# A change to a kernel

A Trainium2 kernel in raw Bass. Each change is traced through the code before it is run; then its result is given, and at the end why.

## The inputs

From the reference program:

~~~python
D_MODEL = 1024
BATCH = 1
SEQ = 1024
DEPTH = 1
HEAD_DIM = 64
D_A = D_MODEL // 4
D_B = 3 * D_MODEL // 8
D_C = 3 * D_MODEL // 8
D_MIX = D_A + D_B + D_C
N_HEADS_A = D_A // HEAD_DIM
N_BLOCKS_B = D_B // HEAD_DIM
N_HEADS_C = D_C // HEAD_DIM
CHUNK = 128
CONV_B = 4
LRU_C = 8.0
LORA_W = 64
LORA_A = 64
LORA_G = 128
D_FF = 2816
CONV_FF = 3
N_MOD = 6
EPS = 1e-6
LN_EPS = 1e-5
GN_EPS = 64e-5
P_A = 2 * D_A
P_B = 2 * D_B
P_C = 3 * D_C + LORA_W + LORA_A + LORA_G
P_IN = P_A + P_B + P_C
_first_inputs = first_inputs
_narrow_inputs = first_inputs
CHUNK_2 = 64
D_MIX_2 = D_MODEL
S5_WIDTH = D_MIX_2 // 2
S5_GROUP = 16
S5_GROUPS = S5_WIDTH // S5_GROUP
S5_STATE = 64
S5_DT_MIN = 0.001
S5_DT_MAX = 0.1
RET_WIDTH = D_MIX_2 - S5_WIDTH
RET_HEADS = 4
RET_DV = RET_WIDTH // RET_HEADS
RET_DK = RET_DV // 2
D_IN = S5_WIDTH + 2 * RET_HEADS * RET_DK + 2 * RET_WIDTH
CONV_W = 3
ROPE_BASE = 10000.0
DEEPNORM_ALPHA = (2.0 * DEPTH) ** 0.25
DEEPNORM_BETA = (8.0 * DEPTH) ** -0.25
def setup_inputs(seed=0):
    out = dict(first_inputs(seed))
    for name, value in second_inputs(seed + 1).items():
        if name != "x":
            out[name + "_2"] = value
    return out
def setup_inputs(seed=0):
    import zlib
    import numpy as np
    out = dict(_drawn_inputs(seed))
    spreads = {}
    factors = {'rwkv_k_k': 2.694, 's5_lambda_re_2': 3.237, 's5_glu_b_2': 8.0, 's5_out_gain_2': 4.303}
    for name, (base, spread) in spreads.items():
        noise = np.random.default_rng([zlib.crc32(name.encode()), seed]).standard_normal(out[name].shape)
        drawn = base * np.exp(spread * noise) if base else spread * noise
        out[name] = __import__('jax').numpy.asarray(drawn.astype(out[name].dtype))
    for name, factor in factors.items():
        out[name] = (out[name] * factor).astype(out[name].dtype)
    return out
~~~

## The kernel

This version passes the check below. Parts that the changes do not touch are left out, as marked.

~~~python
from contextlib import ExitStack
import numpy as np
import concourse.bass as bass
from concourse import mybir
F32 = mybir.dt.float32
BF16 = mybir.dt.bfloat16
F32R = mybir.dt.float32r
I32 = mybir.dt.int32
ALU = mybir.AluOpType
ACT = mybir.ActivationFunctionType
P = 128
D = 1024
S = 1024
DT = D // P
FF = 2816
FT = FF // P
# ... lines 17 to 43 left out
for _name, _n in [("ident", 128), ("ones", 128), ("block_ones", 128), ("block_mean", 128), ("neg_m1", 128),
# ... lines 45 to 51 left out
def shape_constants():
    c = np.zeros((P, NCONST), np.float32)
    def put(name, a):
        at, n = CONST[name]
# ... lines 56 to 59 left out
    put("ones", 1.0)
# ... lines 61 to 84 left out
    half = 32
    freqs = np.float32(10000.0) ** (-np.arange(half, dtype=np.float32) / np.float32(half))
# ... lines 87 to 90 left out
    return {"const": c, "keep": keep, "ret": ret, "rope": rope, "n_row": n_row}
def build(nc, a):
    with ExitStack() as ctx:
        sems, counts = {}, {}
        def E(name):
            if name not in sems:
                sems[name] = ctx.enter_context(nc.semaphore(name))
            return sems[name]
# ... lines 99 to 125 left out
        def const(name):
            at, n = CONST[name]
            return cst[:, at:at + n]
        def small(at, n=1):
# ... lines 130 to 146 left out
        plan, place, ordinal = [], {}, {}
        n_by = {"act": 0, "dve": 0}
        def use(name, eng):
            n_by[eng] += 1
            place[name] = len(plan)
            ordinal[name] = n_by[eng]
# ... lines 153 to 227 left out
        def did(eng, ins, name):
            counts[name] = counts.get(name, 0) + 1
            ins.then_inc(E(name), 1)
            eng.wait_ge(E(name), counts[name])
            return counts[name]
        def filled(eng, name):
            eng.wait_ge(E("pt_filled"), place[name] + 1)
        def emptied(eng, ins, name, who):
            did(eng, ins, f"pt_emptied_{who}")
        def claim(pe, name):
            at = place[name] - 4
            if at >= 0:
                other, who = plan[at]
                pe.wait_ge(E(f"pt_emptied_{who}"), ordinal[other])
# ... lines 242 to 263 left out
        def token_rows(pe, name, ready, rows):
            claim(pe, name)
            pe.wait_ge(E(ready[0]), ready[1])
            for st in range(8):
                ins = pe.matmul(pt(name)[:, st * P:(st + 1) * P], rows(st), const("ident"), start=True, stop=True,
                                skip_group_check=True)
            ins.then_inc(E("pt_filled"), 1)
        def one_row(st):
            return small(RS + st).to_broadcast([P, P])
        def head_rows(pe, name, ready, at):
            claim(pe, name)
            pe.wait_ge(E(ready[0]), ready[1])
            for st in range(8):
                for h in range(2):
                    ins = pe.matmul(pt(name)[h * HD:(h + 1) * HD, st * P:(st + 1) * P],
                                    small(at + 2 * st + h).to_broadcast([P, HD]), const("ident"), start=True, stop=True,
# ... lines 280 to 340 left out
        def core_pool(pool):
# ... lines 342 to 344 left out
            pool.wait_ge(E("pt_emptied_dve"), ordinal["bon2"])
# ... lines 346 to 356 left out
        def core_act(act):
            act.wait_ge(E("core_zeroed"), 9)
            for c in range(NC):
                tt = slice(c * CH, (c + 1) * CH)
                for i in range(3):
                    q = 3 * c + i
                    act.wait_ge(E("transposed"), q + 1)
                    did(act, act.activation(w(CC[i])[:, 0:384], bank_x(i)[:, 0:384], ACT.Copy), "seq_major")
                    vdst = w(CC[i])[:, 512:768].rearrange("p (a n) -> p a n", n=64)[:, 0:4:3, :]
                    did(act, act.activation(vdst, bank_x(i)[:, 384:512].rearrange("p (a n) -> p a n", n=64), ACT.Copy),
                        "v_seq_major")
                for i in range(3):
                    act.wait_ge(E("mv_done"), 3 * c + i + 1)
                    did(act, act.activation(w(CC[i])[:, 384:512], bank_x(i)[:, 0:128], ACT.Copy), "mv_kept")
                for i in range(3):
                    act.wait_ge(E("zu_done"), 3 * c + i + 1)
                    for h in range(2):
                        dst = w(CD[i])[:, h * 256:h * 256 + 256].rearrange("p (x n) -> p x n", x=2)[:, :, h * 64:h * 64 + 64]
                        did(act, act.activation(dst, bank_t(i)[:, h * P:h * P + P].rearrange("p (x n) -> p x n", x=2),
                                                ACT.Copy, scale=-1.0), "zu_kept")
                for i in range(3):
                    act.wait_ge(E("chunk_done"), 3 * c + i + 1)
                    did(act, act.activation(w(Z + i)[:, tt], bank_t(i)[:, 0:128], ACT.Copy), "o_kept")
        def core_dve(dve):
# ... lines 381 to 384 left out
            def rep(m):
                return m.unsqueeze(1).to_broadcast([P, 2, P])
            dve.wait_ge(E("core_zeroed"), 9)
            dve.wait_ge(E("keep_in"), 16)
            for c in range(NC):
# ... lines 390 to 396 left out
                for i in range(3):
                    t4 = inverse(i).rearrange("p (h x n) -> p h x n", h=2, x=2)
                    V_(dve.tensor_tensor(t4[:, :, 1, :], w(CA[i]).rearrange("p (h n) -> p h n", h=2)[:, :, 0:128],
                                         rep(const("neg_m1t")), ALU.mult))
                    dve.wait_ge(E("l_done"), 3 * c + i + 1)
                    V_(dve.tensor_tensor(t4[:, :, 0, :], heads(bank_t(i)[:, 0:256], P), rep(const("neg_m1")), ALU.mult))
                    flat = inverse(i).rearrange("p (x n) -> p x n", x=4)
                    V_(dve.tensor_tensor(flat, flat, const("ident").unsqueeze(1).to_broadcast([P, 4, P]), ALU.add),
                       "inverse_ready")
                for n, b in enumerate(LEVELS):
                    for i in range(3):
                        dve.wait_ge(E("x_done"), (c * 6 + n) * 3 + i + 1)
                        V_(dve.tensor_tensor(heads(xbuf(i), P), heads(bank_x(i)[:, 0:256], P), rep(const(f"level{b}")),
# ... lines 410 to 420 left out
                for i in range(3):
                    dve.wait_ge(E("rg_done"), 3 * c + i + 1)
                    V_(dve.tensor_tensor(rbuf(i), bank_x(i)[:, 0:128], w(RR + i)[:, tt], ALU.add), "r_ready")
                    V_(dve.tensor_tensor(gbuf(i), bank_x(i)[:, 128:256], const("block_ones"), ALU.mult), "g_ready")
                for i in range(3):
                    dve.wait_ge(E("chunk_done"), 3 * c + i + 1)
                    V_(dve.scalar_tensor_tensor(state(i), bank_x(i)[:, 0:128], small(PEND + 8 * i + c),
                                                const("block_ones"), ALU.mult, ALU.mult), "state_new")
        def core_pe(pe):
            pe.wait_ge(E("pt_emptied_dve"), ordinal["o2"])
            pe.wait_ge(E("core_zeroed"), 9)
            for c in range(NC):
                tt = slice(c * CH, (c + 1) * CH)
                for i in range(3):
                    if c > 0:
                        pe.wait_ge(E("state_new"), 3 * (c - 1) + i + 1)
                    for x, s in enumerate((Z + i, B + i, KK + i, VV + i)):
                        ins = pe.transpose(bank_x(i)[:, x * P:x * P + P], w(s)[:, tt], const("ident"))
# ... lines 439 to 497 left out
                for i in range(3):
# ... lines 499 to 512 left out
                    pe.matmul(n, const("ident"), s_scaled(i), start=False, stop=True,
# ... lines 514 to 516 left out
        def after_core_sp(sp):
            for m in range(8):
# ... lines 519 to 529 left out
                if m == 4:
                    sp.wait_ge(E("pt_emptied_dve"), ordinal["bon2"])
# ... lines 532 to 556 left out
        def after_core_pe(pe):
            for i in range(3):
                stats_matmuls(pe, f"gm{i}", Z + i, 1, const("block_mean"), None)
            wout_pe(pe, 3, (0, 1))
            for i in range(3):
                pe.wait_ge(E("gn_squares"), i + 1)
                token_sums(pe, f"gv{i}", w(RR + i), heads_of(), 2)
            wout_pe(pe, 4, (0, 1))
            wout_pe(pe, 5, (0, 1))
            for i in range(3):
                head_rows(pe, f"gb{i}", ("gn_sqrt", i + 1), GNS + 16 * i)
            wout_pe(pe, 6, (0, 1))
            wout_pe(pe, 7, (0, 1))
            woc = EX[:, 0:3, :].rearrange("p a n -> p (a n)").rearrange("p (m n) -> p m n", m=8)
            for m in range(8):
                linear(pe, f"f{m}", lambda k, m=m: woc[:, m, k * P:(k + 1) * P], YC,
                       (lambda: pe.wait_ge(E("woc_in"), 128)) if m == 0 else None, ("y_c", 0) if m == 0 else None)
            pe.wait_ge(E("square_sums"), 7)
            token_sums(pe, "ss2", w(SQ2[0]), const("ones")[:, 0:1], 1)
            token_rows(pe, "rb2", ("rstd_sqrt", 2), one_row)
            ffn_pe(pe, 0)
            pe.wait_ge(E("ffn_added"), 16)
            pe.wait_ge(E("square_sums"), 14)
            token_sums(pe, "ssf", w(SQF[0]), const("ones")[:, 0:1], 1)
            token_rows(pe, "rbf", ("rstd_sqrt", 3), one_row)
        SQF = (8, 9, 10, 11, 12, 13, 14, 15)
        SQ2 = (24, 25, 26, 27, 28, 29, 18, 19)
        def rms_act(act, squares, wait_x, k_rstd):
            for k in range(8):
                act.wait_ge(E(wait_x[0]), wait_x[1] + k + 1)
                did(act, act.activation(w(squares[k]), w(X + k), ACT.Square), "squares")
            rstd_act(act, k_rstd)
        def rstd_act(act, n):
            act.wait_ge(E("rstd_recip"), n)
            did(act, act.activation(small(RS, 8), small(RS, 8), ACT.Sqrt), "rstd_sqrt")
        def rstd_dve(dve, name, scale, eps):
            filled(dve, name)
            did(dve, dve.tensor_scalar(small(RS, 8), pt(name)[:, 0:8], scale, eps, ALU.mult, ALU.add), "pt_emptied_dve")
            did(dve, dve.reciprocal(small(RS, 8), small(RS, 8)), "rstd_recip")
        def after_core_act(act):
            for i in range(3):
                act.wait_ge(E("pt_emptied_dve"), ordinal[f"gm{i}"])
                did(act, act.activation(w(RR + i), w(Z + i), ACT.Square), "gn_squares")
# ... lines 600 to 605 stand in the diff
                    act.wait_ge(E("h_scaled"), 7 + k + 1)
                else:
                    act.wait_ge(E("pt_emptied_dve"), ordinal["rb2"])
                did(act, act.activation(hi(H + k), w(SQ2[k]), ACT.Identity, bias=small(MOD + 24 + k)), "rhs_hi")
            ffn_act(act, 0, "ffn_conv_w", "ffn_conv_b")
            rms_act(act, SQF, ("ffn_added", 8), 3)
        def after_core_dve(dve):
            def V_(ins, name="dve_step"):
                return did(dve, ins, name)
            for i in range(3):
                dve.wait_ge(E("o_kept"), 3 * (NC - 1) + i + 1)
                filled(dve, f"gm{i}")
                V_(dve.tensor_tensor(w(Z + i), w(Z + i), pt(f"gm{i}")[:, :], ALU.subtract), "pt_emptied_dve")
            wout_dve(dve, 3)
            for i in range(3):
                filled(dve, f"gv{i}")
                V_(dve.tensor_scalar(small(GNS + 16 * i, 16), pt(f"gv{i}")[:, 0:16], 1.0 / HD, GN_EPS, ALU.mult, ALU.add),
                   "pt_emptied_dve")
                V_(dve.reciprocal(small(GNS + 16 * i, 16), small(GNS + 16 * i, 16)), "gn_recip")
            wout_dve(dve, 4)
            wout_dve(dve, 5)
            for i in range(3):
                filled(dve, f"gb{i}")
                V_(dve.scalar_tensor_tensor(w(Z + i), w(Z + i), col("rwkv_ln_w", i), pt(f"gb{i}")[:, :], ALU.mult, ALU.mult),
                   "pt_emptied_dve")
                V_(dve.scalar_tensor_tensor(w(Z + i), w(Z + i), col("rwkv_ln_b", i), w(BV[i]), ALU.add, ALU.add))
                V_(dve.tensor_tensor(w(YC[i]), w(Z + i), w(GG[i]), ALU.mult), "y_c")
            wout_dve(dve, 6)
            wout_dve(dve, 7)
            for m in range(8):
                filled(dve, f"f{m}")
                V_(dve.scalar_tensor_tensor(w(X + m), pt(f"f{m}")[:, :], small(MOD + 16 + m), w(XP[m]), ALU.mult, ALU.add),
                   "pt_emptied_dve")
                add_square(dve, SQ2, 8, m - 1)
            add_square(dve, SQ2, 8, 7)
            rstd_dve(dve, "ss2", 1.0 / D, EPS)
            filled(dve, "rb2")
            for k in range(9):
                if k < 8:
                    V_(dve.scalar_tensor_tensor(w(SQ2[k]), w(X + k), small(G2 + k), pt("rb2")[:, :], ALU.mult, ALU.mult),
                       "h_scaled" if k < 7 else "pt_emptied_dve")
                if k > 0:
                    dve.wait_ge(E("rhs_hi"), 8 + k)
# ... lines 649 to 652 left out
            rstd_dve(dve, "ssf", 1.0 / D, EPS)
# ... lines 654 to 660 left out
                    V_(dve.tensor_tensor(lo(HLO, k - 1), w(X + k - 1), hi(H + k - 1).bitcast(F32), ALU.subtract), "rhs_split")
        def add_square(dve, squares, base, k):
            if k >= 1:
                dve.wait_ge(E("squares"), base + k + 1)
                did(dve, dve.tensor_tensor(w(squares[0]), w(squares[0]), w(squares[k]), ALU.add), "square_sums")
        X_ORDER = (0, 1, 4, 5, 2, 3, 6, 7)
        XSUM = (23, 38)
        XB = (X, H)
        def x_hi(t, k):
            return HR[:, k, :] if t == 0 else HR0[:, k, :]
        def add_x(dve, t, k):
            if k >= 1:
                acc = w(XSUM[t])
                did(dve, dve.tensor_tensor(acc, w(H) if k == 1 else acc, w(H + k), ALU.add), "x_sums")
        FH = FT // 2
        WCOLS = FH * P
        HIDTMP = 33
        def w_raw(n, cols):
            return W[:, WRAW:WRAW + 3, :].rearrange("p a n -> p (a n)")[:, (n % 2) * WCOLS:(n % 2) * WCOLS + cols]
        def w_hi(n, cols):
            return WR[:, :, :].rearrange("p a n -> p (a n)")[:, (n % 2) * WCOLS:(n % 2) * WCOLS + cols]
        def w_lo(n, cols):
            flat = M45[:, :, :].rearrange("p a n -> p (a n)").bitcast(BF16)
            return flat[:, (n % 2) * WCOLS:(n % 2) * WCOLS + cols]
        def hidden_lo(j):
            return M27[:, j // 2, :].bitcast(BF16)[:, (j % 2) * S:(j % 2) * S + S]
        JOBS = 2 * (2 * FH + 8)
        def ffn_sp(sp, t, up, down):
            n = 0
            for half in range(2):
                for j in range(FH):
                    for g in range(2):
                        if JOBS * t + n >= 2:
                            sp.wait_ge(E("ffn_w_split"), JOBS * t + n - 1)
                        sp.dma_start(w_raw(n, D), up[half * FH + j, :, g, :]).then_inc(E(f"ffn_w_in{n % 2}"), 16)
                        n += 1
                for m in range(8):
                    sp.wait_ge(E("ffn_w_split"), JOBS * t + n - 1)
                    sp.dma_start(w_raw(n, WCOLS), down[m, :, half * WCOLS:(half + 1) * WCOLS])\
                        .then_inc(E(f"ffn_w_in{n % 2}"), 16)
                    n += 1
        def ffn_pool(pool, t):
            n = 0
# ... lines 704 to 717 stand in the diff
        def ffn_pt(t, n):
            return PT[(FFN_PT[t] + n) % 4]
        def pt_released(at):
            t, half, i = at // JOBS, at % JOBS // (JOBS // 2), at % (JOBS // 2)
            if i < 2 * FH:
                return E("ffn_product" if i % 2 else "ffn_conv"), FT * t + FH * half + i // 2 + 1
            return E("ffn_added"), 16 * t + 8 * half + i - 2 * FH + 1
        def ffn_pe(pe, t):
            def claim_first(n):
                other, who = plan[FFN_PT[t] - 4 + n]
                pe.wait_ge(E(f"pt_emptied_{who}"), ordinal[other])
            def passes(out, n, cols, ks, x_hi, x_lo, first, last, wait=None):
                for k in ks:
                    if wait:
                        wait(k)
                    pe.matmul(out, w_hi(n, cols)[:, k * P:k * P + P], x_hi(k), start=first and k == ks[0], stop=False,
                              skip_group_check=True)
                for k in ks:
                    pe.matmul(out, top_half(w_hi(n, cols))[:, k * P:k * P + P], x_lo(k), start=False, stop=False,
                              skip_group_check=True)
                for k in ks:
                    ins = pe.matmul(out, w_lo(n, cols)[:, k * P:k * P + P], top_half(x_hi(k)), start=False,
                                    stop=last and k == ks[-1], skip_group_check=True)
                return ins
            n = 0
            for half in range(2):
                for j in range(FH):
                    for g in range(2):
                        at = JOBS * t + n
                        pe.wait_ge(E("ffn_w_split"), at + 1)
                        if n >= 4:
                            pe.wait_ge(*pt_released(at - 4))
                        else:
                            claim_first(n)
                        for h in range(2):
                            seq = slice(h * 512, h * 512 + 512)
                            early = half == 0 and j == 0 and g == 0 and h == 0
                            ins = passes(ffn_pt(t, n)[:, seq], n, D, range(8), lambda k: x_hi(t, k)[:, seq],
                                         lambda k: lo(HLO, k)[:, seq], True, True,
                                         (lambda k: pe.wait_ge(E("rhs_split"), 8 + 16 * t + k + 1)) if early else None)
                        ins.then_inc(E("ffn_w_used"), 1)
                        n += 1
                for m in range(8):
                    at = JOBS * t + n
                    pe.wait_ge(E("ffn_w_split"), at + 1)
                    pe.wait_ge(*pt_released(at - 4))
                    for ks in (range(FH - 1), (FH - 1,)):
                        for h in range(2):
                            seq = slice(h * 512, h * 512 + 512)
                            early = m == 0 and h == 0
                            ins = passes(ffn_pt(t, n)[:, seq], n, WCOLS, ks, lambda k: HH[:, k, seq],
                                         lambda k: hidden_lo(k)[:, seq], ks[0] == 0, ks[0] > 0,
                                         (lambda k: pe.wait_ge(E("ffn_hidden"), FT * t + FH * half + k + 1))
                                         if early else None)
                    ins.then_inc(E("ffn_w_used"), 1)
# ... lines 773 to 778 stand in the diff
                for j in range(FH):
                    f = half * FH + j
                    tmp = M27[:, HIDTMP - 27 + j % 2, :]
                    act.wait_ge(E("ffn_w_used"), up_job(t, half, j, 0) + 1)
                    if FT * t + f >= 2:
# ... lines 784 to 793 stand in the diff
                    f = half * FH + j
                    tmp = M27[:, HIDTMP - 27 + j % 2, :]
                    gate, val = ffn_pt(t, up_job(t, half, j, 0)), ffn_pt(t, up_job(t, half, j, 1))
                    dve.wait_ge(E("ffn_tap"), FT * t + f + 1)
                    did(dve, dve.scalar_tensor_tensor(tmp[:, 1:], gate[:, :S - 1], col(cw, FT + f), tmp[:, 1:],
                                                      ALU.mult, ALU.add), "ffn_conv1")
                    did(dve, dve.scalar_tensor_tensor(tmp[:, 2:], gate[:, :S - 2], col(cw, f), tmp[:, 2:],
                                                      ALU.mult, ALU.add), "ffn_conv")
                    dve.wait_ge(E("ffn_silu"), FT * t + f + 1)
                    dve.wait_ge(E("ffn_w_used"), up_job(t, half, j, 1) + 1)
                    did(dve, dve.tensor_tensor(tmp, tmp, val[:, :], ALU.mult), "ffn_product")
                    dve.wait_ge(E("ffn_hidden_hi"), FT * t + f + 1)
                    did(dve, dve.tensor_tensor(hidden_lo(j), tmp, HH[:, j, :].bitcast(F32), ALU.subtract), "ffn_hidden")
                for m in range(8):
                    n = JOBS * t + half * (2 * FH + 8) + 2 * FH + m
                    dve.wait_ge(E("ffn_w_used"), n + 1)
                    xm = w(XB[t] + m)
                    if t == 0:
                        ins = dve.scalar_tensor_tensor(xm, ffn_pt(t, n)[:, :], gain(m), xm, ALU.mult, ALU.add)
                    else:
                        ins = dve.scalar_tensor_tensor(xm, xm, alpha if half == 0 else 1.0, ffn_pt(t, n)[:, :],
                                                       ALU.mult, ALU.add)
                    did(dve, ins, "ffn_added")
                    if half == 1:
                        if t == 0:
                            add_square(dve, SQF, 16, m - 1)
                        else:
                            add_x(dve, 1, m)
            if t == 0:
                add_square(dve, SQF, 16, 7)
        COS_, SIN_, BR, BRS, CLS, TMP = 32, 33, 34, 37, 6, 47
        XT_, XST, TP, P1, P2, GS = 0, 1, 2, 3, 4, 5
        UST, Q2, K2, V2, GATE = 16, 20, 22, 24, (50, 51, 48, 49)
        SB, SC, SCOEF, ROPE, RETC = 48, 49, 31, 50, 7
        flat28 = W[:, 28:31, :].rearrange("p a n -> p (a n)")
        CL = flat28[:, 0:1152].rearrange("p (g j c) -> p g j c", g=8, j=9)
        BPAD = flat28[:, 1152:2288]
        PWR = flat28[:, 2288:2576].rearrange("p (j g) -> p j g", j=9)
        PWI = flat28[:, 2576:2864].rearrange("p (j g) -> p j g", j=9)
        QR = w(SCOEF)[:, 0:256].rearrange("p (j g) -> p j g", j=8)
        QI = w(SCOEF)[:, 256:512].rearrange("p (j g) -> p j g", j=8)
        B1 = w(SB)[:, 0:512].rearrange("p (g c) -> p g c", g=32)
        B2 = w(SB)[:, 512:1024].rearrange("p (g c) -> p g c", g=32)
# ... lines 837 to 869 left out
        def mixer2_sp(sp):
            def load(n):
                if n < NJOBS2:
                    if n < 2:
                        sp.wait_ge(E("ffn_w_split"), JOBS)
# ... lines 875 to 881 left out
            sp.wait_ge(E("ffn_w_used"), JOBS)
            sp.dma_start(w(SCOEF)[:, 512:640], a["s5_cols"]).then_inc(E("s5_in"), 16)
            sp.dma_start(NROW, a["n_row"]).then_inc(E("s5_in"), 16)
            for k in range(8):
                if k < 7:
                    sp.wait_ge(E("x2"), k + 1)
                else:
                    sp.wait_ge(E("pt_emptied_dve"), ordinal["rbf"])
                sp.dma_start(a["x2_scratch"][:, k, :], w(X + k)).then_inc(E("x2_out"), 16)
            for it in ORDER2:
# ... lines 892 to 898 left out
                if it == "q0":
                    for q in range(4):
                        sp.wait_ge(E("pt_emptied_act"), ordinal[f"b2u{q}"])
# ... lines 902 to 925 left out
        def mixer2_pool(pool):
            def G_(ins, name="pool_step"):
                return did(pool, ins, name)
            def split_lo(n):
                if n < NJOBS2:
                    pool.wait_ge(E("w_hi"), NJOBS1 + n + 1)
                    G_(pool.tensor_tensor(p1_lo(n), p2_raw(n), p1_hi(n).bitcast(F32), ALU.subtract), "w_split")
            def bc(m, q):
                return m[:, 8 * q:8 * q + 8, :].unsqueeze(2).to_broadcast([P, 8, 8, 16])
            def pw(m, q, rev, j0=0):
# ... lines 936 to 938 left out
                return v.rearrange("p j g -> p g j").unsqueeze(3).to_broadcast([P, 8, 8, 16])
# ... lines 940 to 967 left out
            pool.wait_ge(E("ffn_w_used"), JOBS)
# ... lines 969 to 987 left out
        def mixer2_pe(pe):
# ... lines 989 to 1023 left out
            def values(r):
                for v in (2 * r, 2 * r + 1):
                    claim(pe, f"b2v{v}")
                for kp in range(4):
                    n = job2[f"V{r}k{kp}"]
                    pe.wait_ge(E("w_split"), NJOBS1 + n + 1)
                    for s in range(4):
# ... lines 1031 to 1033 left out
                        for k2 in range(2):
                            k = 2 * kp + k2
                            cols = slice(k2 * 512, k2 * 512 + 512)
                            mm(out, hi(H + k)[:, tok], p1_hi(n)[:, cols], k == 0, False)
                        for k2 in range(2):
                            k = 2 * kp + k2
                            cols = slice(k2 * 512, k2 * 512 + 512)
                            mm(out, lo(HLO, k)[:, tok], top_half(p1_hi(n)[:, cols]), False, False)
                        for k2 in range(2):
                            k = 2 * kp + k2
                            cols = slice(k2 * 512, k2 * 512 + 512)
                            ins = mm(out, top_half(hi(H + k)[:, tok]), p1_lo(n)[:, cols], False, k == 7)
# ... lines 1046 to 1056 left out
            def s5_step(step, q):
                if step == "A":
                    pe.wait_ge(E("br_ready"), q + 1)
                    per_group(f"br{q}", lambda o, g: pe.transpose(o, grp(BR, g), const("ident")))
                    pe.wait_ge(E("brs_ready"), q + 1)
                    per_group(f"brs{q}", lambda o, g: pe.transpose(o, grp(BRS, g), const("ident")))
# ... lines 1063 to 1070 left out
                if step == "B":
                    pe.wait_ge(E("u_back"), 128)
                    pe.wait_ge(E("pt_emptied_act"), ordinal[f"brs{q}"])
                    per_group(f"xx{q}", lambda o, g: mm(o, grp(XT_, g), grp(UST + q, g)))
                    per_group(f"xs{q}", lambda o, g: mm(o, grp(XST, g), grp(UST + q, g)))
                if step == "C":
                    pe.wait_ge(E("pt_emptied_dve"), ordinal[f"tp{q}"])
# ... lines 1078 to 1084 left out
            for it in ORDER2:
# ... lines 1086 to 1093 left out
                elif it[0] == "swap":
                    i = it[1]
                    linear(pe, f"swap{i}", lambda k: const("swap_halves"), [Q2 + i],
                           lambda i=i: pe.wait_ge(E("pt_emptied_act"), ordinal[f"b2{'qk'[i // 2]}{i % 2}"]))
                else:
                    s5_step(*it)
            pe.wait_ge(E("pt_emptied_dve"), ordinal["swap3"])
# ... lines 1101 to 1104 left out
            def keys(i):
                per_group(f"kt{i}", lambda o, st: pe.transpose(o, w(K2 + i)[:, st * P:(st + 1) * P], const("ident")))
# ... lines 1107 to 1118 left out
            pe.wait_ge(E("pt_emptied_act"), ordinal["b2v3"])
            def kv(i, st):
                if st == 0:
                    claim(pe, f"kv{i}")
                    pe.wait_ge(E("pt_emptied_act"), ordinal[f"kt{i}"])
# ... lines 1124 to 1129 left out
            def retained(i, st):
# ... lines 1131 to 1133 left out
                if st == 0:
                    pe.wait_ge(E("pt_emptied_dve"), ordinal[f"sc{2 * i + 1}"])
# ... lines 1136 to 1139 left out
                else:
                    pe.wait_ge(E(f"state2_{i}"), 29)
                    pe.wait_ge(E("pt_emptied_dve"), ordinal[f"kv{i}"])
# ... lines 1143 to 1163 left out
            pe.wait_ge(E("pt_emptied_act"), ordinal["roB1"])
            for h in range(4):
                stats_matmuls(pe, f"rm{h}", SCS[h], 1, const("ones"), None)
            ones = const("ones")[:, 0:1]
            def variance(h):
                pe.wait_ge(E("ret_squares"), h + 1)
                token_sums(pe, f"rv{h}", w(KZ[h]), ones, 1)
# ... lines 1171 to 1173 left out
            token_sums(pe, "ss5", w(YS[0]), ones, 1)
# ... lines 1175 to 1177 left out
            for h in range(4):
                token_rows(pe, f"rr{h}", ("ret_sqrt", h + 1), lambda st, h=h: small(RVS + 8 * h + st).to_broadcast([P, P]))
# ... lines 1180 to 1200 left out
            for t, sq, base in ((1, range(26, 34), 24), (2, range(0, 8), 32)):
                if t == 2:
                    pe.wait_ge(E("ffn_added"), 32)
                stats_matmuls(pe, f"lm{t}", [XSUM[t - 1]], 1, const("ones"), ("x_sums", 7 * t - 1))
                claim(pe, f"lv{t}")
                for k in range(8):
                    pe.wait_ge(E("squares"), base + k + 1)
                    for st in range(8):
                        ins = pe.matmul(pt(f"lv{t}")[:, st:st + 1], w(sq[k])[:, st * P:(st + 1) * P], ones,
# ... lines 1210 to 1214 left out
        def mixer2_act(act):
# ... lines 1216 to 1219 left out
            def split_hi(n):
                if n < NJOBS2:
                    act.wait_ge(E(f"w_in{n % 2}"), 16 * ((NJOBS1 + 9 - n % 2) // 2 + n // 2 + 1))
                    A_(p1_hi(n), p2_raw(n), ACT.Copy, "w_hi")
            act.wait_ge(E("ffn_w_used"), JOBS)
            split_hi(0)
            split_hi(1)
            for k in range(8):
                if k < 7:
                    act.wait_ge(E("x2"), k + 1)
                else:
                    act.wait_ge(E("pt_emptied_dve"), ordinal["rbf"])
                A_(hi(H + k), w(X + k), ACT.Copy, "rhs_hi")
# ... lines 1233 to 1243 left out
            for it in ORDER2:
                if it in PROJ2:
                    nm = "b2" + it
                    filled(act, nm)
                    if it[0] == "u":
                        A_(w(UST + int(it[1])).rearrange("p (s n) -> p s n", s=8),
                           pt(nm)[:, :].rearrange("p (n s) -> p s n", s=8), ACT.Copy, "pt_emptied_act")
                    elif it[0] in "qk":
                        A_(w((Q2 if it[0] == "q" else K2) + int(it[1])), pt(nm)[:, :], ACT.Copy, "pt_emptied_act")
                    else:
                        g = int(it[1])
                        if g == 0:
                            act.wait_ge(E("pt_emptied_dve"), ordinal["swap3"])
# ... lines 1257 to 1260 left out
                elif isinstance(it, str):
# ... lines 1262 to 1265 left out
                    for v in (2 * r, 2 * r + 1):
                        filled(act, f"b2v{v}")
                        A_(w(V2 + v), pt(f"b2v{v}")[:, :], ACT.Copy, "pt_emptied_act")
                    split_hi(jobs_of(it)[3] + 3)
                elif it[0] == "A":
                    q = it[1]
                    if q > 0:
                        act.wait_ge(E("pt_emptied_dve"), ordinal[f"xs{q - 1}"])
                    for nm, dst in (("br", XT_), ("brs", XST)):
                        filled(act, f"{nm}{q}")
                        A_(w(dst), pt(f"{nm}{q}")[:, :], ACT.Copy, "pt_emptied_act")
# ... lines 1277 to 1287 left out
            for i in range(2):
                filled(act, f"kt{i}")
                src = pt(f"kt{i}")[:, :].rearrange("p (s h n) -> p s h n", s=8, h=2)
                for j in range(2):
                    for hh in range(2):
                        dst = w(KZ[2 * i + j]).rearrange("p (s h n) -> p s h n", s=8, h=2)[:, :, hh, :]
                        last = i * 2 + hh
                        A_(dst, src[:, :, hh, :], ACT.Copy, "pt_emptied_act" if j * hh else "act_step",
                           scale=const("ret_zeta")[:, 4 * j + last:4 * j + last + 1])
            for m in range(4):
                filled(act, f"glu{m}")
                A_(w(TS[m]), pt(f"glu{m}")[:, :], ACT.Sigmoid, "pt_emptied_act", bias=col("s5_glu_b_2", m))
            for i in range(2):
                act.wait_ge(E(f"ro_step{i}"), 4)
                for hh in range(2):
                    A_(w(SCS[2 * i + hh])[:, 0:512], pt(f"roA{i}")[:, hh * 512:hh * 512 + 512], ACT.Copy,
                       "pt_emptied_act" if hh else "act_step")
            for i in range(2):
                filled(act, f"roB{i}")
                for hh in range(2):
                    A_(w(SCS[2 * i + hh])[:, 512:1024], pt(f"roB{i}")[:, hh * 512:hh * 512 + 512], ACT.Copy,
                       "pt_emptied_act" if hh else "act_step")
            for h in range(4):
                act.wait_ge(E("pt_emptied_dve"), ordinal[f"rm{h}"])
                A_(w(KZ[h]), w(SCS[h]), ACT.Square, "ret_squares")
            for m in range(4):
                act.wait_ge(E("s5_gated"), m + 1)
                A_(w(YS[m]), w(TS[m]), ACT.Square, "s5_squares")
            act.wait_ge(E("ret_recip"), 2)
            for h in range(2):
                A_(small(RVS + 8 * h, 8), small(RVS + 8 * h, 8), ACT.Sqrt, "ret_sqrt")
            rstd_act(act, 4)
            act.wait_ge(E("ret_recip"), 4)
            for h in range(2, 4):
                A_(small(RVS + 8 * h, 8), small(RVS + 8 * h, 8), ACT.Sqrt, "ret_sqrt")
            for m in range(4):
                if m < 3:
                    act.wait_ge(E("y_s5"), m + 1)
                else:
                    act.wait_ge(E("pt_emptied_dve"), ordinal["rs5"])
                A_(HR0[:, m, :], w(YS[m]), ACT.Copy, "y_s5_hi")
            for h in range(4):
                act.wait_ge(E("y_ret"), h + 1)
                A_(HR0[:, 4 + h, :], w(SCS[h]), ACT.Copy, "y_ret_hi")
            for n in range(job2["pa3"], NJOBS2):
# ... lines 1333 to 1338 stand in the diff
                    else:
                        act.wait_ge(E("pt_emptied_dve"), ordinal[f"lm{t}"])
                    A_(w(sq[k]), w(H + k), ACT.Square, "squares")
                rstd_act(act, 4 + t)
                for k in range(8):
                    if k < 7:
                        act.wait_ge(E("ln_scaled"), 7 * (t - 1) + k + 1)
                    else:
                        act.wait_ge(E("pt_emptied_dve"), ordinal[f"rl{t}"])
                    A_(w(H + k), w(H + k), ACT.Identity, f"x{2 + t}_ready", bias=col(f"ln{t}_b_2", k))
                    if t == 1:
                        A_(x_hi(1, k), w(H + k), ACT.Copy, "rhs_hi")
                if t == 1:
                    ffn_act(act, 1, "ffn_conv_w_2", "ffn_conv_b_2")
        def mixer2_dve(dve):
            def V_(ins, name="dve_step"):
                return did(dve, ins, name)
            c = s5c
            dve.wait_ge(E("s5_dt"), 1)
            V_(dve.tensor_tensor(c(XRE), c(LRE), c(DTC), ALU.mult))
            V_(dve.tensor_tensor(c(TURN), c(LIM), c(DTC), ALU.mult))
            V_(dve.tensor_scalar(c(TA), c(TURN), 1.0 / (2 * np.pi), RND, ALU.mult, ALU.add))
            V_(dve.tensor_scalar(c(TA), c(TA), RND, None, ALU.subtract))
            V_(dve.scalar_tensor_tensor(c(TURN), c(TA), -6.28125, c(TURN), ALU.mult, ALU.add))
            V_(dve.scalar_tensor_tensor(c(TURN), c(TA), -(2 * np.pi - 6.28125), c(TURN), ALU.mult, ALU.add))
            V_(dve.tensor_scalar(c(TURN), c(TURN), 1.0 / (2 * np.pi), None, ALU.mult))
            def frac(dst, tmp):
                V_(dve.tensor_scalar(tmp, dst, RND, RND, ALU.add, ALU.subtract))
                V_(dve.tensor_tensor(dst, dst, tmp, ALU.subtract))
            sh = [P, 9, 32]
            jrow = NROW[:, 0:9].unsqueeze(2).to_broadcast(sh)
            tmp = w(TMP)[:, 0:288].rearrange("p (j g) -> p j g", j=9)
            tmp2 = w(TMP)[:, 288:576].rearrange("p (j g) -> p j g", j=9)
            V_(dve.tensor_tensor(PWI, jrow, c(TURN).unsqueeze(1).to_broadcast(sh), ALU.mult))
            frac(PWI, tmp)
            V_(dve.tensor_scalar(PWR, PWI, 0.25, None, ALU.add))
            frac(PWR, tmp)
            V_(dve.tensor_tensor(tmp, jrow, c(XRE).unsqueeze(1).to_broadcast(sh), ALU.mult), "s5_power_args")
            V_(dve.tensor_scalar(c(T8), c(TURN), 8.0, None, ALU.mult))
            frac(c(T8), c(TA))
            dve.wait_ge(E("s5_power_mag"), 1)
            V_(dve.tensor_tensor(PWR, PWR, tmp, ALU.mult))
            V_(dve.tensor_tensor(PWI, PWI, tmp, ALU.mult))
# ... lines 1382 to 1396 left out
            crb, cib = (c(x).unsqueeze(1).to_broadcast(sh8) for x in (CR, CI))
# ... lines 1398 to 1404 left out
            V_(dve.tensor_scalar(w(SB)[:, 512:1024], w(SB)[:, 512:1024], const("sgn_re"), None, ALU.mult))
            V_(dve.tensor_scalar(w(SC)[:, 0:512], w(SC)[:, 0:512], const("sgn_im"), None, ALU.mult))
# ... lines 1407 to 1409 left out
            def tables(q):
# ... lines 1411 to 1415 left out
                V_(dve.tensor_tensor(g3(w(SIN_)), NROW.unsqueeze(1).to_broadcast(s8),
                                     c(T8)[:, gs].unsqueeze(2).to_broadcast(s8), ALU.mult))
# ... lines 1418 to 1424 left out
            for it in ORDER2:
# ... lines 1426 to 1436 left out
                    V_(dve.tensor_tensor(s, s, p, ALU.add), "pt_emptied_dve")
                if step == "A":
# ... lines 1439 to 1441 left out
                    V_(dve.tensor_tensor(g3(w(TP)), const("ident").unsqueeze(1).to_broadcast([P, 8, P]),
                                         c(DCOL)[:, gs].unsqueeze(2).to_broadcast([P, 8, P]), ALU.mult))
                    V_(dve.tensor_tensor(w(TP), w(TP), pt(f"tp{q}")[:, :], ALU.add), "pt_emptied_dve")
                if step == "B":
# ... lines 1446 to 1449 left out
                    V_(dve.tensor_tensor(w(GS), pt(f"xx{q}")[:, :], w(COS_), ALU.mult), "pt_emptied_dve")
                    filled(dve, f"xs{q}")
                    V_(dve.tensor_tensor(w(BRS), pt(f"xs{q}")[:, :], w(SIN_), ALU.mult), "pt_emptied_dve")
                    V_(dve.tensor_tensor(w(GS), w(GS), w(BRS), ALU.add), "s5_demod")
                    for g in range(8):
                        gg = w(GS)[:, g * P:(g + 1) * P]
                        V_(dve.tensor_tensor_scan(gg, c(XRE)[:, 8 * q + g:8 * q + g + 1].to_broadcast([P, P]), gg, 0.0,
# ... lines 1457 to 1467 left out
            def score(h):
                filled(dve, f"sc{h}")
                V_(dve.tensor_tensor(g3(w(SCS[h])), g3(pt(f"sc{h}")[:, :]),
                                     w(RETC)[:, h * P:(h + 1) * P].unsqueeze(1).to_broadcast([P, 8, P]), ALU.mult),
# ... lines 1472 to 1478 left out
            for i in range(2):
                V_(dve.tensor_tensor(w(QX[i]).rearrange("p (s n) -> p s n", s=8), w(Q2 + i).rearrange("p (s n) -> p s n", s=8),
                                     w(RETC)[:, 512 + P * i:640 + P * i].unsqueeze(1).to_broadcast([P, 8, P]), ALU.mult),
                   "qx_ready")
            for n in range(15):
                st = n // 2
                for i in range(2):
# ... lines 1486 to 1489 left out
                    for hh in range(2):
                        rows, cols = slice(64 * hh, 64 * hh + 64), hh * P
                        at = (n % 2) * 256 + (st % 2) * 512 + cols
                        V_(dve.scalar_tensor_tensor(
                            w(STB[i])[rows, ((n + 1) % 4) * 256 + cols:((n + 1) % 4) * 256 + cols + P],
                            w(STB[i])[rows, (n % 4) * 256 + cols:(n % 4) * 256 + cols + P],
                            const("ret_chunk")[rows, i:i + 1], pt(f"kv{i}")[rows, at:at + P], ALU.mult, ALU.add),
# ... lines 1497 to 1501 left out
            dve.wait_ge(E("pt_emptied_act"), ordinal["glu3"])
# ... lines 1503 to 1540 left out
                V_(dve.scalar_tensor_tensor(w(H + m), w(H + m), ALPHA, pt(f"p{m}a")[:, :], ALU.mult, ALU.add), "pt_emptied_dve")
            for m in range(8):
                filled(dve, f"p{m}b")
                V_(dve.tensor_tensor(w(H + m), w(H + m), pt(f"p{m}b")[:, :], ALU.add), "pt_emptied_dve")
                add_x(dve, 0, m)
            for t in (1, 2):
                filled(dve, f"lm{t}")
                for k in range(8):
                    V_(dve.scalar_tensor_tensor(w(H + k), pt(f"lm{t}")[:, :], -1.0 / D, w(H + k), ALU.mult, ALU.add),
                       "centered" if k < 7 else "pt_emptied_dve")
                rstd_dve(dve, f"lv{t}", 1.0 / D, LN_EPS)
# ... lines 1552 to 1605 left out
        def _(pool):
            for n in range(NJOBS1):
                pool.wait_ge(E("w_hi"), n + 1)
                did(pool, pool.tensor_tensor(p1_lo(n), p1_raw(n), p1_hi(n).bitcast(F32), ALU.subtract), "w_split")
            core_pool(pool)
            pool.wait_ge(E("pt_emptied_dve"), ordinal["f4"])
            ffn_pool(pool, 0)
            mixer2_pool(pool)
            pool.wait_ge(E("pt_filled"), place["p7b"] + 1)
            ffn_pool(pool, 1)
        @block.tensor
        def _(pe):
            pe.wait_ge(E("par_in"), 16)
            claim(pe, "ss1")
            for n, k in enumerate(X_ORDER):
                pe.wait_ge(E("squares"), n + 1)
                for st in range(8):
                    ins = pe.matmul(pt("ss1")[:, st:st + 1], w(H + k)[:, st * P:(st + 1) * P], const("ones")[:, 0:1],
# ... lines 1624 to 1647 left out
            for g in range(2):
# ... lines 1649 to 1651 left out
                for t in range(4):
                    tok = slice((4 * g + t) * P, (4 * g + t + 1) * P)
                    out = pt(f"vA{g}")[:, t * 256:t * 256 + 256]
                    for k in range(8):
                        cols = slice((k % 4) * 256, (k % 4) * 256 + 256)
                        pe.matmul(out, hi(H + k)[:, tok], p1_hi(1 + k // 4)[:, cols], start=(k == 0), stop=False,
                                  skip_group_check=True)
                    for k in range(8):
                        cols = slice((k % 4) * 256, (k % 4) * 256 + 256)
                        pe.matmul(out, lo(HLO, k)[:, tok], top_half(p1_hi(1 + k // 4))[:, cols], start=False, stop=False,
                                  skip_group_check=True)
                    for k in range(8):
                        cols = slice((k % 4) * 256, (k % 4) * 256 + 256)
                        ins = pe.matmul(out, top_half(hi(H + k)[:, tok]), p1_lo(1 + k // 4)[:, cols], start=False,
# ... lines 1666 to 1682 left out
            for i in range(3):
                proj(f"yg{i}")
                for g, nm in enumerate(("ra", "ix")):
                    linear(pe, f"{nm}{i}", lambda k, g=g, i=i: lru_w[:, g, i, :], [XR + i],
                           lambda i=i: (pe.wait_ge(E("pt_emptied_dve"), ordinal[f"xr{i}"]), pe.wait_ge(E("lru_w_in"), 16)))
# ... lines 1688 to 1702 left out
            for i in range(3):
# ... lines 1704 to 1714 left out
                stats_matmuls(pe, f"bon{i}", T2, 1, const("block_ones"), ("bonus_products", i))
# ... lines 1716 to 1720 left out
        def _(act):
            for q in (2, 3):
                act.dma_start(W[:, X + 2 * q:X + 2 * q + 2, :], a["xT"][:, 2 * q:2 * q + 2, :]).then_inc(E(f"x_in{q}"), 16)
            act.dma_start(cst[:, :], a["const"]).then_inc(E("par_in"), 16)
# ... lines 1725 to 1728 left out
            def split_hi(n):
                if n < NJOBS1:
                    act.wait_ge(E(f"w_in{n % 2}"), 16 * (n // 2 + 1))
                    did(act, act.activation(p1_hi(n), p1_raw(n), ACT.Copy), "w_hi")
# ... lines 1733 to 1740 left out
            for k in range(8):
                if k < 7:
                    act.wait_ge(E("h_scaled"), k + 1)
                else:
                    act.wait_ge(E("pt_emptied_dve"), ordinal["rb1"])
# ... lines 1746 to 1789 left out
            def c_first(j):
                filled(act, f"c{j}")
                did(act, act.activation(w(dst[j]), pt(f"c{j}")[:, :], ACT.Copy, scale=small(OMM + j)), "c_first")
# ... lines 1793 to 1800 left out
            act.wait_ge(E("pt_emptied_dve"), ordinal["c10"])
# ... lines 1802 to 1806 left out
            for i in range(3):
                first, second, third = BESIDE[i]
                if i > 0:
                    act.wait_ge(E("pt_emptied_dve"), ordinal[f"bon{i - 1}"])
# ... lines 1811 to 1815 left out
                emptied(act, act.activation(w(GG[i]), pt(f"lg{i}")[:, :], ACT.Copy), f"lg{i}", "act")
# ... lines 1817 to 1826 left out
                did(act, act.activation(small(PEND + 8 * i, 8), w(T1)[:, CH - 1::CH], ACT.Copy), "p_end")
# ... lines 1828 to 1833 left out
        def _(dve):
# ... lines 1835 to 1837 left out
            for n, q in enumerate((0, 1, 3, 2)):
# ... lines 1839 to 1842 left out
                if n == 1:
                    rstd_dve(dve, "ss1", 1.0 / D, EPS)
# ... lines 1845 to 1869 left out
            V_(dve.tensor_tensor(w(T)[:, 0:512].rearrange("p (h t) -> p h t", h=4),
                                 w(T)[:, 0:512].rearrange("p (h t) -> p h t", h=4),
                                 const("causal").unsqueeze(1).to_broadcast([P, 4, P]), ALU.mult), "spatial_masked")
            mod_tail(8)
            dve.wait_ge(E("pt_emptied_act"), ordinal["vA1"])
# ... lines 1875 to 1894 left out
            for op, at in ((ALU.mult, 0), (ALU.add, 256)):
                V_(dve.tensor_tensor(vv, vv, w(T + 1)[:, at:at + 256].unsqueeze(1).to_broadcast([P, 8, 256]), op), "v_normed")
            conv(1)
            conv(2)
            for i in range(2):
                for hh in range(2):
# ... lines 1901 to 1905 left out
                    V_(dve.tensor_tensor(w(T + 2)[rows].rearrange("p (c t) -> p c t", t=P),
                                         pt(nm)[rows].rearrange("p (c t) -> p c t", t=P),
                                         bs[rows, i, :].unsqueeze(1).to_broadcast([64, 8, P]), ALU.add), "pt_emptied_dve")
# ... lines 1909 to 1944 left out
            one = const("ones")
            for i in range(3):
# ... lines 1947 to 1949 left out
                dve.wait_ge(E("pt_emptied_act"), ordinal[f"lw{i}"])
# ... lines 1951 to 1956 left out
                V_(dve.tensor_tensor(cum, cum, small(PMID + 8 * i, 8).unsqueeze(2).to_broadcast([P, NC, CH]), ALU.subtract))
# ... lines 1958 to 1960 left out
                V_(dve.tensor_scalar(small(KKS, 16), pt(f"kks{i}")[:, 0:16], 1e-24, None, ALU.max), "pt_emptied_dve")
                V_(dve.reciprocal(small(KKS, 16), small(KKS, 16)), "kk_recip")
                filled(dve, f"kkb{i}")
                V_(dve.tensor_tensor(kk, kk, pt(f"kkb{i}")[:, :], ALU.mult), "pt_emptied_dve")
                dve.wait_ge(E("decay_exp"), i + 1)
                V_(dve.tensor_tensor(w(Z + i), kk, w(T4), ALU.mult), "z_ready")
                dve.wait_ge(E("pt_emptied_act"), ordinal[f"la{i}"])
# ... lines 1968 to 1978 left out
                V_(dve.tensor_tensor(w(BV[i]), pt(f"bon{i}")[:, :], v, ALU.mult), "pt_emptied_dve")
# ... lines 1980 to 1983 left out
def second_arrays(g, tiles, spread):
# ... lines 1985 to 1991 left out
    cols = np.concatenate([rows(g["s5_lambda_re_2"][0]), rows(g["s5_lambda_im_2"][0]), spread(g["s5_log_step_2"][0]),
# ... lines 1993 to 1998 left out
    return {
        "w_in_2": tiles(w_in), "w_v_2": w_in[:, 1024:1536].reshape(8, P, 512).transpose(1, 0, 2).reshape(P, 4, 1024),
        "s5_cols": cols, "s5_bc": bc, "w_glu": glu, "w_out_2": out,
        "w_up_2": np.stack([tiles(up[:, :FF]), tiles(up[:, FF:])], 2).reshape(FT, P, 2, D),
        "w_down_2": tiles(g["ffn_w_down_2"][0]),
    }
def kernel(**inputs):
# ... lines 2006 to 2026 left out
    w_up = np.stack([tiles(w_up[:, :FF]), tiles(w_up[:, FF:])], 2).reshape(FT, P, 2, D)
    w_in = g["w_in"][0]
    arrays = {
        "xT": g["x"][0].T.reshape(DT, P, S).transpose(1, 0, 2), "c_rows": spread(g["c"][0]), "vectors": vec,
        "w_mod": g["w_mod"][0].T.reshape(48, P, D).transpose(1, 0, 2),
# ... lines 2032 to 2051 left out
    return np.ascontiguousarray(y.transpose(1, 0, 2).reshape(D, S).T)[None]
~~~

## The check

Each version is built for the chip and then run in the instruction-level simulator with its race detector on. The run must end, and the outputs must be finite and agree with the reference within bounds. A version can fail by a data race, a semaphore race, a deadlock, NaN or inf, wrong values, a read of memory that it has not written, or a refusal by the build. The simulator fills memory that was never written with NaN and refuses most reads of bytes that still belong to an earlier tile.

## Change 1, to the kernel above

~~~diff
--- before.py
+++ after.py
@@ -600,6 +600,9 @@
             for i in range(3):
                 act.wait_ge(E("gn_recip"), i + 1)
                 did(act, act.activation(small(GNS + 16 * i, 16), small(GNS + 16 * i, 16), ACT.Sqrt), "gn_sqrt")
+            act.wait_ge(E("pt_emptied_dve"), ordinal["f4"])
+            ffn_high(act, 0, 0)
+            ffn_high(act, 0, 1)
             rms_act(act, SQ2, ("pt_emptied_dve", ordinal["f0"] - 1), 2)
             for k in range(8):
                 if k < 7:
@@ -704,14 +707,7 @@
             for half in range(2):
                 for job in range(2 * FH + 8):
                     cols = D if job < 2 * FH else WCOLS
-                    at = JOBS * t + n
-                    if at >= 2:
-                        pool.wait_ge(E("ffn_w_used"), at - 1)
-                    pool.wait_ge(E(f"ffn_w_in{n % 2}"), 16 * (at // 2 + 1))
-                    did(pool, pool.tensor_tensor(w_hi(n, cols).rearrange("p (k n) -> p k n", n=P),
-                                                 w_raw(n, cols).rearrange("p (k n) -> p k n", n=P),
-                                                 const("ones").unsqueeze(1).to_broadcast([P, cols // P, P]), ALU.mult),
-                        "ffn_w_hi")
+                    pool.wait_ge(E("ffn_w_hi"), JOBS * t + n + 1)
                     did(pool, pool.tensor_tensor(w_lo(n, cols), w_raw(n, cols), w_hi(n, cols).bitcast(F32), ALU.subtract),
                         "ffn_w_split")
                     n += 1
@@ -773,6 +769,14 @@
                     n += 1
         def up_job(t, half, j, g):
             return JOBS * t + half * (2 * FH + 8) + 2 * j + g
+        def ffn_high(act, t, n):
+            if n < JOBS:
+                at = JOBS * t + n
+                cols = D if n % (JOBS // 2) < 2 * FH else WCOLS
+                if at >= 2:
+                    act.wait_ge(E("ffn_w_used"), at - 1)
+                act.wait_ge(E(f"ffn_w_in{n % 2}"), 16 * (at // 2 + 1))
+                did(act, act.activation(w_hi(n, cols), w_raw(n, cols), ACT.Copy), "ffn_w_hi")
         def ffn_act(act, t, cw, cb):
             act.wait_ge(E("vec_in"), 16)
             for half in range(2):
@@ -784,10 +788,14 @@
                         act.wait_ge(E("ffn_hidden"), FT * t + f - 1)
                     did(act, act.activation(tmp, ffn_pt(t, up_job(t, half, j, 0))[:, :], ACT.Identity, bias=col(cb, f),
                                             scale=col(cw, 2 * FT + f)), "ffn_tap")
+                    ffn_high(act, t, up_job(0, half, j, 0) + 2)
                     act.wait_ge(E("ffn_conv"), FT * t + f + 1)
                     did(act, act.activation(tmp, tmp, ACT.Silu), "ffn_silu")
+                    ffn_high(act, t, up_job(0, half, j, 1) + 2)
                     act.wait_ge(E("ffn_product"), FT * t + f + 1)
                     did(act, act.activation(HH[:, j, :], tmp, ACT.Copy), "ffn_hidden_hi")
+                for m in range(8):
+                    ffn_high(act, t, half * (2 * FH + 8) + 2 * FH + m + 2)
         def ffn_dve(dve, t, cw, gain, alpha):
             for half in range(2):
                 for j in range(FH):
@@ -1333,6 +1341,10 @@
                 p2_done(act, n - 3)
                 split_hi(n)
             for t, sq in ((1, range(26, 34)), (2, range(0, 8))):
+                if t == 1:
+                    filled(act, "p7b")
+                    ffn_high(act, 1, 0)
+                    ffn_high(act, 1, 1)
                 for k in range(8):
                     if k < 7:
                         act.wait_ge(E("centered"), 7 * (t - 1) + k + 1)
~~~

### Trace

1. The diff by hunks.
- `after_core_act`: after the `gn_sqrt` loop and before `rms_act(act, SQ2, ...)`, ScalarE gains `wait_ge(E("pt_emptied_dve"), ordinal["f4"])`, then `ffn_high` for jobs 0 and 1 of t=0.
- `ffn_pool`: the high-part multiply and its waits on `ffn_w_used` and `ffn_w_in{n % 2}` leave. A wait on `ffn_w_hi` >= JOBS*t+n+1 comes in.
- New `ffn_high`: ScalarE Copy from `w_raw(n)` to `w_hi(n)`, with the two removed waits, incrementing `ffn_w_hi`.
- `ffn_act`: `ffn_high` after the tap, after the silu, and in a loop of eight after each half.
- `mixer2_act`: `filled(act, "p7b")` and jobs 0 and 1 of t=1 before the squares of t=1.

2. Constants: FF=2816, FT=22, FH=11, JOBS = 2*(22+8) = 60. Each half has 30 jobs: 22 up and 8 down. `ffn_high` picks cols by `n % 30 < 22`, which agrees with the Pool's `job < 2 * FH`.

3. Is the new instruction legal? It is an SBUF to SBUF Copy on ScalarE into the same kind of high-part view that `split_hi` writes with `act.activation(p1_hi(n), p1_raw(n), ACT.Copy)`. The printed code already rounds that way and subtracts it with `.bitcast(F32)`. The arithmetic also matches the old multiply by ones. Nothing here is out of rule.

4. Do the removed Pool waits leave a hazard on `w_lo` or `w_raw`? The Pool writes `w_lo(n)` only after `ffn_w_hi` >= at+1. ScalarE reaches that increment only after `ffn_w_used` >= at-1 and the `ffn_w_in` count. So slot n%2 of `w_lo` is free (job n-2 used) and the raw data has landed. SP reloads raw slot n%2 after `ffn_w_split` >= at-1, meaning job n-2 has been split, and that split followed the high copy of n-2. The chain holds. With JOBS even, 16*(at//2+1) counts each parity: at=60 gives 16*31, which is the 31st load on `ffn_w_in0`.

5. Does the job order in `ffn_act` cover every job once? The prologue does 0 and 1. For j=0, `up_job(0,0,0,0)+2` = 2 and `up_job(0,0,0,1)+2` = 3. For j=10 the calls are 22 and 23. The m loop of half 0 gives 24..31, the last two being the first up jobs of half 1. Half 1 goes 32..53, then 54..59, and `n < JOBS` drops 60 and 61. All sixty are made, in order.

6. Could ScalarE block inside `ffn_act`? At the tap of j the wait is `ffn_w_used` >= up_job(j,0)+1, and the following `ffn_high` of n+2 wants exactly that value. After the silu, `ffn_high` wants up_job(j,1)+1. The PE's job up(j,1) needs its split, made earlier, and `pt_released(at-4)`, the product of j-2, also earlier. That is reachable.

7. The tail of half 1, t=0, is tighter. `ffn_high` of 59 waits `ffn_w_used` >= 58, so PE job 57 must finish. Job 57 waits `pt_released(53)`: i=23, giving `ffn_added` >= 8+1+1 = 10. DVE makes #9 at m=0 and #10 at m=1. Its first `add_square` that waits, k=1 at m=2, asks for `squares` >= 18 and comes after #11. ScalarE therefore leaves `ffn_act` and supplies the squares in time, with little margin.

8. The same question applies to the prologue: does DVE reach `f4` without help from ScalarE? ScalarE's order in `after_core_act` is now: `gn_sqrt` loop, wait `pt_emptied_dve` >= ordinal["f4"], two `ffn_high`, then `rms_act(act, SQ2, ...)`, which makes the squares.
DVE's order in `after_core_dve` is `for m in range(8)`: filled f{m}, the scaled add incrementing `pt_emptied_dve`, then `add_square(dve, SQ2, 8, m - 1)`.
- m=0: count reaches ordinal[f0]; `add_square` with k=-1 does nothing.
- m=1: count reaches ordinal[f1]; k=0 does nothing.
- m=2: count reaches ordinal[f2]; k=1 passes `if k >= 1` and issues `dve.wait_ge(E("squares"), 8 + 1 + 1)`, that is 10.

9. Who can raise `squares` to 10? The first norm accounts for 8: the PE's `ss1` loop waits `squares` up to n+1 = 8. The bases 8 (SQ2), 16 (SQF), 24 and 32 (lm1, lm2) confirm eight per norm. Numbers 9 and 10 come from `rms_act(act, SQ2, ...)` at k=0 and k=1, as `did(act, ..., "squares")`. The group-norm squares go to `gn_squares`, a different semaphore. `rms_act` stands behind the new wait on the ScalarE queue.

10. Could the count for ordinal["f4"] be met earlier? `rms_act` is called with ordinal["f0"]-1 and waits for that plus k+1, so f0..f7 have consecutive DVE ordinals and ordinal["f4"] = ordinal["f0"]+4. DVE stops at ordinal["f0"]+2. Its increments of this semaphore are made in program order, each followed by its own wait in `did`. No other engine increments it, since `did(..., "pt_emptied_dve")` is a DVE call throughout the printed code. The two missing counts, f3 and f4, both lie behind the `squares` wait.

11. Did this cycle exist before? The Pool had the `f4` wait in its own block and makes no squares, while ScalarE went straight to `rms_act` with waits f0, f1, and so on. Putting the f4 wait ahead of the squares closes the loop: ScalarE waits for DVE's f4, and DVE at m=2 waits for ScalarE's square k=1. The Trainium skill's page on debugging hangs calls this an unsatisfiable set of semaphore waits. Both queues are strict FIFO by its TensorE page, so nothing behind the waits can pass.

12. The t=1 prologue, for completeness: `filled(act, "p7b")` needs PE's p7b. DVE's path to it is p{m}a, p{m}b and `add_x`, which wait on no ScalarE square in the printed lines. The squares of t=1 follow `centered`. No cycle appears there, though lines 1503 to 1540 are partly left out.

13. Weighing: the moved high copy is consistent in values, slots and semaphore counts. The wait placed before `rms_act(act, SQ2, ...)` produces a cycle on every schedule, before any FFN job runs. No race or wrong value is met earlier. The forecast is that the run stops, with ScalarE at `pt_emptied_dve` >= ordinal["f4"] and DVE at `squares` >= 10.

Verdict before the run: it deadlocks (chance of passing: 2 in 100).

### Result

The version deadlocked.

~~~text
DeadlockException: Deadlock detected!
simulate(): machine quiescent with 30 timeline(s) still parked — deadlock:
  Core 0: DVE waits for ACT, ACT waits for DVE.
  Core 0: DVE is stuck at I-18327 (TensorTensor, kernel.py:668): squares (Sem156) is 8 and must be >= 10. ACT I-14772 (Activation, kernel.py:587) would add 1, but comes 5 instructions after I-14765, where ACT is stuck; 31 more instructions would add to it.
  Core 0: ACT is stuck at I-14765 (EventSemaphore, just before kernel.py:779): pt_emptied_dve (Sem118) is 49 and must be >= 51. DVE I-18330 (TensorScalarPtr, kernel.py:640) would add 1, but comes 2 instructions after I-18327, where DVE is stuck; 66 more instructions would add to it.
  Core 0: SP is stuck a
~~~

## Trying a fix

Steps 8 to 11 found it: ScalarE stands at `pt_emptied_dve` 49 of 51, DVE at `squares` 8 of 10. The repair tried here lets ScalarE reach the SQ2 squares before the added wait for f4; after the `rhs_hi` loop, no earlier ScalarE work of the norm stays behind that wait.

~~~diff
--- before.py
+++ after.py
@@ -601,7 +601,4 @@
                 act.wait_ge(E("gn_recip"), i + 1)
                 did(act, act.activation(small(GNS + 16 * i, 16), small(GNS + 16 * i, 16), ACT.Sqrt), "gn_sqrt")
-            act.wait_ge(E("pt_emptied_dve"), ordinal["f4"])
-            ffn_high(act, 0, 0)
-            ffn_high(act, 0, 1)
             rms_act(act, SQ2, ("pt_emptied_dve", ordinal["f0"] - 1), 2)
             for k in range(8):
@@ -611,4 +608,7 @@
                     act.wait_ge(E("pt_emptied_dve"), ordinal["rb2"])
                 did(act, act.activation(hi(H + k), w(SQ2[k]), ACT.Identity, bias=small(MOD + 24 + k)), "rhs_hi")
+            act.wait_ge(E("pt_emptied_dve"), ordinal["f4"])
+            ffn_high(act, 0, 0)
+            ffn_high(act, 0, 1)
             ffn_act(act, 0, "ffn_conv_w", "ffn_conv_b")
             rms_act(act, SQF, ("ffn_added", 8), 3)
~~~

The squares, the root and the `rhs_hi` copies need no FFN weight, so DVE passes m=2 and f4 is reached. Jobs 0 and 1 still precede `ffn_act`, and the counts of `ffn_w_hi` stay in order. What remains is a second fault hidden by the first: a left-out SP wait, or an overlap of buffers at the t=1 prologue, where ScalarE now writes. The printed waits show neither, so a pass is likely. Chance of passing: 88 in 100.

The patched version passed the check.

The pass confirms that the wait no longer closes a cycle in the simulator; the patched version was not run on a chip. This is a cure, and the high copies stay on ScalarE. Jobs 0 and 1 give up their place ahead of the `rhs_hi` copies, more order than this cycle needs: directly after `rms_act` is another place that breaks it; the SP waits ahead of the first FFN loads are left out. The f4 wait is now redundant, since the loop already waits for `ordinal["rb2"]`.

## Why change 1 failed

A wait must not stand ahead of its own engine's increments that the awaited engine needs before it reaches the awaited count. This follows from the two programs in the code. In the printed code before the change, the f4 wait stood only on the Pool queue, which supplies no `squares`.

A chip would hang too, by the FIFO queues of step 11; the chip case was not run.

The trace in hindsight. The forecast of a deadlock was right. Steps 8 to 10 decided it, and they hold. Step 10 took the ordinals of f0 to f7 as consecutive from the `rms_act` arguments, and the message's gap of two fits that. Step 12 rested partly on left-out lines; the patched version keeps the t=1 prologue, and its pass settles that doubt for the simulator, and likewise the slot and count checks of steps 4 to 7. No second fault showed.

To carry over. When work and its wait move onto another engine's queue, list what that engine issues after the new wait, and check whether the awaited engine needs any of those increments before it reaches the awaited count.
